# A change to a kernel

A Trainium2 kernel in Tile for eight cores. Each change is traced through the code before it is run; then its result is given, and at the end why.

## The reference

~~~python
import math
import jax, jax.numpy as jnp
from jax import lax
import numpy as np
D_MODEL = 1024
BATCH = 1
SEQ = 2048
DEPTH = 1
MIX_WIDTH = D_MODEL
SB_WIDTH = D_MODEL // 2
SB_HEADS = 8
SB_HEAD_DIM = SB_WIDTH // SB_HEADS
POOL_WIDTH = MIX_WIDTH - SB_WIDTH
POOL_WINDOWS = (2, 4, 8, 16)
POOL_GROUPS = len(POOL_WINDOWS)
POOL_GROUP_DIM = POOL_WIDTH // POOL_GROUPS
IN_WIDTH = 3 * SB_WIDTH + POOL_WIDTH
D_FF = -(-8 * D_MODEL // (3 * 256)) * 256
Q_BLOCK = 128
N_MOD = 6
EPS = 1e-6
kernel_name = "hybrid_stickbreak_pool_block"
def rmsnorm(x, g):
    xf = x.astype(jnp.float32)
    y = xf * lax.rsqrt(jnp.mean(xf * xf, axis=-1, keepdims=True) + EPS)
    return (y * g.astype(jnp.float32)).astype(x.dtype)
def stick_breaking_attention(q, k, v):
    S = q.shape[2]
    inv_sqrt = 1.0 / math.sqrt(q.shape[-1])
    outs = []
    for i in range(S // Q_BLOCK):
        L = (i + 1) * Q_BLOCK
        qb = q[:, :, i * Q_BLOCK:L].astype(jnp.float32)
        kb = k[:, :, :L].astype(jnp.float32)
        vb = v[:, :, :L].astype(jnp.float32)
        z = jnp.einsum('bhqd,bhkd->bhqk', qb, kb) * inv_sqrt
        t_idx = i * Q_BLOCK + jnp.arange(Q_BLOCK)[:, None]
        s_idx = jnp.arange(L)[None, :]
        mask = s_idx < t_idx
        log1m = jnp.where(mask, -jax.nn.softplus(z), 0.0)
        after = lax.cumsum(log1m, axis=3, reverse=True) - log1m
        logw = jax.nn.log_sigmoid(z) + after
        w = jnp.where(mask, jnp.exp(jnp.where(mask, logw, 0.0)), 0.0)
        outs.append(jnp.einsum('bhqk,bhkd->bhqd', w, vb))
    return jnp.concatenate(outs, axis=2).astype(v.dtype)
def pooling_mixer(u, w_pool, pool_scale):
    B, S, P = u.shape
    uf = u.astype(jnp.float32)
    cs = jnp.concatenate([jnp.zeros((B, 1, P), jnp.float32), jnp.cumsum(uf, axis=1)], axis=1)
    t = jnp.arange(S)
    parts = []
    for g, win in enumerate(POOL_WINDOWS):
        sl = slice(g * POOL_GROUP_DIM, (g + 1) * POOL_GROUP_DIM)
        lo = jnp.maximum(t + 1 - win, 0)
        cnt = (t + 1 - lo).astype(jnp.float32)
        csg = cs[..., sl]
        mean = (csg[:, 1:] - csg[:, lo]) / cnt[None, :, None]
        parts.append(mean - uf[..., sl])
    pooled = jnp.stack(parts, axis=2)
    y = jnp.einsum('bsgc,gcd->bsgd', pooled, w_pool.astype(jnp.float32)).reshape(B, S, P)
    return (y * pool_scale.astype(jnp.float32)).astype(u.dtype)
def setup_float32(seed: int = 0) -> dict:
    key = jax.random.key(0)
    ks = jax.random.split(key, 16)
    f32 = jnp.float32
    def nrm(k, shape, fan_in):
        return jax.random.normal(k, shape, f32) * fan_in ** -0.5
    def gain(k):
        return 1.0 + 0.05 * jax.random.normal(k, (DEPTH, D_MODEL), f32)
    return {
        "x": jax.random.normal(ks[0], (BATCH, SEQ, D_MODEL), f32),
        "c": jax.random.normal(ks[1], (BATCH, D_MODEL), f32),
        "w_cond": nrm(ks[2], (DEPTH, D_MODEL, N_MOD * D_MODEL), D_MODEL),
        "b_cond": 0.01 * jax.random.normal(ks[3], (DEPTH, N_MOD * D_MODEL), f32),
        "g_mix_pre": gain(ks[4]),
        "g_mix_post": gain(ks[5]),
        "w_in": nrm(ks[6], (DEPTH, D_MODEL, IN_WIDTH), D_MODEL),
        "w_pool": nrm(ks[7], (DEPTH, POOL_GROUPS, POOL_GROUP_DIM, POOL_GROUP_DIM), POOL_GROUP_DIM),
        "pool_scale": 1.0 + 0.1 * jax.random.normal(ks[8], (DEPTH, POOL_WIDTH), f32),
        "w_out": nrm(ks[9], (DEPTH, MIX_WIDTH, D_MODEL), MIX_WIDTH),
        "g_ffn_pre": gain(ks[10]),
        "g_ffn_post": gain(ks[11]),
        "w_gate": nrm(ks[12], (DEPTH, D_MODEL, D_FF), D_MODEL),
        "w_up": nrm(ks[13], (DEPTH, D_MODEL, D_FF), D_MODEL),
        "w_down": nrm(ks[14], (DEPTH, D_FF, D_MODEL), D_FF),
    }
def reference_float32(x, c, w_cond, b_cond, g_mix_pre, g_mix_post, w_in, w_pool, pool_scale,
              w_out, g_ffn_pre, g_ffn_post, w_gate, w_up, w_down):
    B, S, D = x.shape
    for l in range(DEPTH):
        mod = jax.nn.silu(c) @ w_cond[l] + b_cond[l]
        shift_m, scale_m, gate_m, shift_f, scale_f, gate_f = [
            m[:, None, :] for m in jnp.split(mod, N_MOD, axis=-1)]
        h = rmsnorm(x, g_mix_pre[l]) * (1.0 + scale_m) + shift_m
        proj = h @ w_in[l]
        q, k, v, u = jnp.split(proj, [SB_WIDTH, 2 * SB_WIDTH, 3 * SB_WIDTH], axis=-1)
        to_heads = lambda a: a.reshape(B, S, SB_HEADS, SB_HEAD_DIM).transpose(0, 2, 1, 3)
        attn = stick_breaking_attention(to_heads(q), to_heads(k), to_heads(v))
        attn = attn.transpose(0, 2, 1, 3).reshape(B, S, SB_WIDTH)
        pool = pooling_mixer(u, w_pool[l], pool_scale[l])
        mix = jnp.concatenate([attn, pool], axis=-1) @ w_out[l]
        x = x + gate_m * rmsnorm(mix, g_mix_post[l])
        h = rmsnorm(x, g_ffn_pre[l]) * (1.0 + scale_f) + shift_f
        f = (jax.nn.silu(h @ w_gate[l]) * (h @ w_up[l])) @ w_down[l]
        x = x + gate_f * rmsnorm(f, g_ffn_post[l])
    return x
_drawn_inputs = setup_float32
def setup_float32(seed=0):
    import zlib
    import numpy as np
    out = dict(_drawn_inputs(seed))
    spreads = {}
    factors = {'b_cond': 3.724}
    for name, (base, spread) in spreads.items():
        noise = np.random.default_rng([zlib.crc32(name.encode()), seed]).standard_normal(out[name].shape)
        drawn = base * np.exp(spread * noise) if base else spread * noise
        out[name] = __import__('jax').numpy.asarray(drawn.astype(out[name].dtype))
    for name, factor in factors.items():
        out[name] = (out[name] * factor).astype(out[name].dtype)
    return out
def setup_inputs():
    return {k: jnp.asarray(v).astype(jnp.bfloat16) for k, v in setup_float32(0).items()}
def reference(**inputs):
    out = reference_float32(**{k: v.astype(jnp.float32) for k, v in inputs.items()})
    return jax.tree.map(lambda v: v.astype(jnp.bfloat16), out)
~~~

## The kernel

This version passes the check below.

~~~python
import numpy as np
import ml_dtypes
from concourse import mybir
import concourse.bass as bass
from concourse.masks import make_identity
from concourse.libnrt import PhysicalAddress, get_dma_mask_from_physical, logical_to_physical_core_id
A = mybir.AluOpType
F = mybir.ActivationFunctionType
AX = mybir.AxisListType
BF = mybir.dt.bfloat16
F32 = mybir.dt.float32
EPS = 1e-6
WINS = (2, 4, 8, 16)
NFF = 22
NKT = 8
def input_shard_spec():
    eight = ("core_a", "core_b", "hbm")
    return {"w_cond": (None, eight, None), "c": (None, eight)}
def _bands():
    main = np.zeros((8, 2, 128, 4, 128), np.float32)
    halo = np.zeros((8, 3, 128, 4, 128), np.float32)
    j = np.arange(128)
    for r in range(8):
        for c in range(2):
            t = c * 1024 + r * 128 + j
            for g, win in enumerate(WINS):
                cnt = np.minimum(t + 1, win).astype(np.float32)
                for i in range(128):
                    main[r, c, i, g] = np.where((i <= j) & (i > j - win), 1.0 / cnt, 0.0) - (i == j)
                for p in range(16):
                    row = np.where(p - 16 > j - win, 1.0 / cnt, 0.0)
                    if r > 0:
                        halo[r, c, (r - 1) * 16 + p, g] = row
                    elif c == 1:
                        halo[r, 2, 7 * 16 + p, g] = row
    t = np.concatenate([main, halo], axis=1).transpose(0, 2, 1, 3, 4).reshape(1024, 5 * 512)
    return np.ascontiguousarray(t.astype(ml_dtypes.bfloat16))
def kernel(tc, ins, outs):
    with tc.manual_schedule(engines={mybir.EngineType.PE, mybir.EngineType.Activation, mybir.EngineType.DVE, mybir.EngineType.Pool, mybir.EngineType.SP}):
        _body(tc, ins, outs)
def _body(tc, ins, outs):
    nc = tc.nc
    G = [list(range(8))]
    out = outs[0]
    x = ins["x"]
    w_in = ins["w_in"]
    bands_d = nc.inline_tensor(_bands(), name="bands")
    A2A = dict(rearrange="R p S f -> S p R f")
    AG = dict(repeat="R p f -> S p R f")
    HAL = dict(repeat="R p c f -> S (R p) c f")
    def coll(dsts, srcs, pats):
        with tc.collective(replica_groups=G, shared_outs=dsts, sems=1) as cc:
            yield
            n = 0
            for d, src, pat in zip(dsts, srcs, pats):
                n += cc.remote_dma_broadcast_einops(d, src, remote_sem=cc.sems[0], **pat)
            cc.wait_inc(cc.sems[0], n, acquire=dsts)
        yield
    with tc.sbuf_pool(name="sb", bufs=1) as sb, tc.psum_pool(name="ps", bufs=1) as ps:
        def pd():
            return ps.tile([128, 512], F32, name="d", bufs=2)
        def pg():
            return ps.tile([128, 512], F32, name="g", bufs=2)
        def pz():
            return ps.tile([128, 512], F32, name="z", bufs=2)
        def pt():
            return ps.tile([128, 512], BF, name="t", bufs=1)
        def pat():
            return ps.tile([128, 512], BF, name="avb", tag="av", bufs=1)
        def pa():
            return ps.tile([128, 512], F32, name="av", tag="av", bufs=1)
        regA = sb.tile([128, 22528], BF, name="regA")
        win_t = regA[:, 0:16384].rearrange("p (k f) -> p k f", k=8)
        wc_t = regA[:, 16384:22528]
        wup = regA[:].rearrange("p (k f) -> p k f", k=8)
        wgate_t = sb.tile([128, 22528], BF, name="wgate")
        wgate = wgate_t[:].rearrange("p (k f) -> p k f", k=8)
        wout = sb.tile([128, 8, 1024], BF, name="wout")
        wpool = sb.tile([128, 4, 128], BF, name="wpool")
        xs = sb.tile([128, 2, 1024], BF, name="xs")
        band = sb.tile([128, 5, 4, 128], BF, name="band", tag="bx", bufs=1)
        ident = sb.tile([128, 128], BF, name="ident")
        onesb = sb.tile([128, 128], BF, name="onesb")
        onesf = sb.tile([128, 1], F32, name="onesf")
        nhalf = sb.tile([128, 1], F32, name="nhalf")
        maskb = sb.tile([128, 128], BF, name="maskb")
        ccol = sb.tile([128, 1], BF, name="ccol")
        vrow = sb.tile([128, 128], BF, name="vrow")
        vcol = sb.tile([128, 128], F32, name="vcol")
        rcv = [sb.tile([128, 8, 192], BF, name=f"rcv{c}") for c in range(2)]
        kk = sb.tile([128, 2048], BF, name="kk")
        us = sb.tile([128, 2, 512], BF, name="us")
        hal = sb.tile([128, 2, 512], BF, name="hal")
        jk = sb.tile([128, 512], BF, name="jk")
        mods = sb.tile([128, 48], F32, name="mods")
        acol = sb.tile([128, 2, 8], F32, name="acol")
        sc = sb.tile([128, 1], BF, name="sc")
        sg0 = sb.tile([128, 1], F32, name="sg0")
        nc.vector.memset(nhalf[:], -0.5)
        nc.scalar.activation(sg0[:], nhalf[:], F.Sigmoid)
        nc.vector.memset(onesb[:], 1.0)
        nc.vector.memset(onesf[:], 1.0)
        nc.vector.memset(vrow[:], 0.0)
        nc.vector.memset(us[:, 0], 0.0)
        make_identity(nc, ident[:])
        wrm = pd()
        def warm(n):
            for _ in range(n):
                nc.tensor.matmul(wrm[:], lhsT=onesb[:], rhs=us[:, 0], start=True, stop=True)
        warm(10)
        nc.sync.dma_start(out=ccol[:], in_=ins["c"][0, :].rearrange("(p o) -> p o", o=1))
        nc.sync.dma_start(out=wc_t[:, 0:1024], in_=ins["w_cond"][0, :, 0:1024])
        nc.sync.dma_start(out=wc_t[:, 1024:2048], in_=ins["w_cond"][0, :, 1024:2048])
        pid = nc.sync.partition_id()
        nc.sync.dma_start(out=xs[:, 0], in_=x[0, bass.ds(pid * 128, 128), :])
        nc.scalar.dma_start(out=vrow[0:48, :], in_=ins["b_cond"][0, :].rearrange("(r f) -> r f", f=128))
        for i, n in enumerate(("g_mix_pre", "g_mix_post", "g_ffn_pre", "g_ffn_post")):
            nc.scalar.dma_start(out=vrow[48 + 8 * i:56 + 8 * i, :], in_=ins[n][0, :].rearrange("(r f) -> r f", f=128))
        nc.scalar.dma_start(out=vrow[80:84, :], in_=ins["pool_scale"][0, :].rearrange("(r f) -> r f", f=128))
        def load_win(k):
            nc.sync.dma_start(out=win_t[:, k, 0:1536], in_=w_in[0, k * 128:(k + 1) * 128, 0:1536])
        load_win(0)
        def ms_tile():
            return sb.tile([128, 1], F32, name="ms", bufs=4)
        def rstd_a(ms):
            t = sb.tile([128, 1], F32, name="rt", bufs=2)
            if len(ms) == 1:
                nc.vector.tensor_scalar(t[:], ms[0], EPS, None, A.add)
            else:
                nc.vector.tensor_scalar(t[:], ms[0], ms[1], EPS, A.add, A.add)
            return t
        def rstd_b(t):
            r = sb.tile([128, 1], F32, name="rr", bufs=2)
            nc.gpsimd.tensor_tensor(r[:], t[:], nhalf[:], A.pow)
            return r
        def transp8(src_bf, alt=False):
            tps = [pt(), ps.tile([128, 512], BF, name="db", tag="d", bufs=2) if alt else pat()]
            for k in range(8):
                nc.tensor.transpose(tps[k // 4][:, (k % 4) * 128:(k % 4 + 1) * 128], src_bf[:, k * 128:(k + 1) * 128], ident[:])
            return tps
        def evac_mod(tps, a, sh):
            hT = sb.tile([128, 8, 128], BF, name="hT", bufs=2)
            for k in range(4):
                nc.scalar.activation(hT[:, k], tps[0][:, k * 128:(k + 1) * 128], F.Identity, bias=sh[:, k:k + 1], scale=a[:, k:k + 1])
                j = k + 4
                nc.vector.tensor_scalar(hT[:, j], tps[1][:, k * 128:(k + 1) * 128], a[:, j:j + 1], sh[:, j:j + 1], A.mult, A.add)
            return hT
        nc.scalar.activation(sg0[:], ccol[:], F.Sigmoid)
        nc.vector.tensor_tensor(sc[:], ccol[:], sg0[:], A.mult)
        def mod_mm(lo, hi, tile):
            for j in range(lo, hi):
                nc.tensor.matmul(tile[:, j - lo:j - lo + 1], lhsT=wc_t[:, j * 128:(j + 1) * 128], rhs=sc[:], start=True, stop=True)
        def mod_fin(lo, hi, mg):
            nc.vector.tensor_reduce(mods[:, lo:hi], mg[:].rearrange("p r f -> p f r"), AX.X, A.add)
            nc.vector.tensor_tensor(mods[:, lo:hi], mods[:, lo:hi], vcol[:, lo:hi], A.add)
        pm = pa()
        mod_mm(0, 16, pm)
        warm(4)
        msa = sb.tile([128, 16], F32, name="msa")
        mga = sb.tile([128, 8, 16], F32, name="mga")
        nc.vector.tensor_copy(msa[:], pm[:, 0:16])
        nc.vector.tensor_copy(win_t[:, 1, 0:1], msa[:, 0:1])
        load_win(1)
        nc.sync.dma_start(out=xs[:, 1], in_=x[0, bass.ds(pid * 128 + 1024, 128), :])
        for k in range(2, 8):
            load_win(k)
        def load_u(k):
            nc.sync.dma_start(out=win_t[:, k, 1536:2048], in_=w_in[0, k * 128:(k + 1) * 128, 1536:2048])
        for k in range(4):
            load_u(k)
        xns = []
        def x_chain(c):
            ms = [ms_tile(), ms_tile()]
            for h in range(2):
                nc.scalar.activation(jk[:], xs[:, c, h * 512:(h + 1) * 512], F.Square, scale=1.0 / 32, accum_out=ms[h][:])
            r = rstd_b(rstd_a([ms[0][:], ms[1][:]]))
            xn = sb.tile([128, 1024], BF, name="xn", bufs=1)
            nc.vector.tensor_scalar(xn[:], xs[:, c], r[:], None, A.mult)
            xns.append(xn)
        g0 = coll([mga[:]], [msa[:]], [AG])
        next(g0)
        next(g0)
        x_chain(0)
        for _ in g0:
            pass
        e1src = [[None], [None]]
        e1 = [coll([rcv[c][:]], e1src[c], [A2A]) for c in range(2)]
        next(e1[0])
        vtb = ps.tile([128, 512], BF, name="vtb", tag="g", bufs=2)
        nc.tensor.transpose(vtb[:, 0:128], vrow[:], ident[:])
        nc.vector.tensor_copy(vcol[:], vtb[:, 0:128])
        tp0 = transp8(xns[0])
        warm(3)
        mod_fin(0, 16, mga)
        nc.vector.scalar_tensor_tensor(acol[:, 0], mods[:, 8:16], 1.0, vcol[:, 48:56], A.add, A.mult)
        hT0 = evac_mod(tp0, acol[:, 0], mods[:, 0:8])
        x_chain(1)
        nc.gpsimd.memset(maskb[:], 0.0)
        nc.gpsimd.affine_select(maskb[:], maskb[:], [[-1, 128]], A.is_gt, -1e30, base=0, channel_multiplier=1)
        nc.gpsimd.memset(kk[64:128, :], 0.0)
        NM = 3
        mbuf = [sb.tile([128, 513], F32, name=f"m{i}") for i in range(NM)]
        pbuf = [sb.tile([128, 513], F32, name=f"P{i}") for i in range(4)]
        for i in range(NM):
            nc.vector.memset(mbuf[i][:, 512:513], 1.0)
        def proj_units(c, hT, mk):
            qp, kp = mk(), mk()
            vp = pg()
            for k in range(8):
                for h in range(8):
                    t = (qp, kp)[h // 4]
                    nc.tensor.matmul(t[:, (h % 4) * 128:(h % 4 + 1) * 128], lhsT=win_t[:, k, h * 128:(h + 1) * 128],
                                     rhs=hT[:, k], start=(k == 0 and h % 4 == 0), stop=(k == 7), skip_group_check=True)
                nc.tensor.matmul(vp[:], lhsT=hT[:, k], rhs=win_t[:, k, 1024:1536], start=(k == 0), stop=(k == 7))
                yield
            snd = sb.tile([128, 2048], BF, name="snd", tag="scr", bufs=1)[:, 0:1536].rearrange("p (h f) -> p h f", h=8)
            sv = snd.rearrange("p (a b) f -> p b a f", b=2)
            for b in range(2):
                nc.scalar.copy(sv[0:64, b, :, 0:128], qp[64 * b:64 * b + 64, :].rearrange("p (a t) -> p a t", a=4))
                nc.vector.tensor_copy(sv[64:128, b, :, 0:128], kp[64 * b:64 * b + 64, :].rearrange("p (a t) -> p a t", a=4))
            nc.scalar.copy(snd[:, :, 128:192], vp[:].rearrange("p (h f) -> p h f", h=8))
            if c == 0:
                nc.vector.memset(wc_t[:, 2048:2049], 0.0)
            e1src[c][0] = snd
            for _ in e1[c]:
                pass
            yield
        def copy_k(c):
            nc.vector.tensor_copy(kk[0:64, c * 1024:(c + 1) * 1024].rearrange("p (r t) -> p r t", r=8), rcv[c][64:128, :, 0:128])
        def u_units(hTs):
            for c in range(2):
                up = pg()
                for k in range(8):
                    nc.tensor.matmul(up[:], lhsT=hTs[c][:, k], rhs=win_t[:, k, 1536:2048], start=(k == 0), stop=(k == 7))
                    if k % 2 == 1:
                        yield
                nc.scalar.copy(us[:, c], up[:])
            yield
        gg = []
        msb = sb.tile([128, 32], F32, name="msb")
        mgb = sb.tile([128, 8, 32], F32, name="mgb")
        xb = coll([mgb[:], hal[:]], [msb[:], us[112:128, :, :]], [AG, HAL])
        def mods_b1():
            pm = pg()
            mod_mm(16, 48, pm)
            nc.vector.tensor_copy(msb[:], pm[:, 0:32])
        def mods_b2():
            mod_fin(16, 48, mgb)
            nc.vector.scalar_tensor_tensor(acol[:, 1], mods[:, 32:40], 1.0, vcol[:, 64:72], A.add, A.mult)
            gcs = []
            for i, (mo, go) in enumerate(((16, 56), (40, 72))):
                gc = sb.tile([128, 8], BF, name=f"gc{i}")
                nc.vector.tensor_tensor(gc[:], mods[:, mo:mo + 8], vcol[:, go:go + 8], A.mult)
                gcs.append(gc)
            yield
            for i in range(2):
                if i == 1:
                    yield "gg0"
                g = sb.tile([128, 1024], BF, name=f"gg{i}")
                for h in range(2):
                    gp = pd()
                    for j in range(4):
                        k = h * 4 + j
                        nc.tensor.matmul(gp[:, j * 128:(j + 1) * 128], lhsT=gcs[i][:, k:k + 1].to_broadcast([128, 128]), rhs=ident[:], start=True, stop=True, skip_group_check=True)
                    nc.scalar.copy(g[:, h * 512:(h + 1) * 512], gp[:])
                gg.append(g)
                yield
        pieces = []
        for tb in range(16):
            L = (tb + 1) * 128
            top = (L - 1) // 512
            for j in range(top, -1, -1):
                lo, hi = j * 512, min(j * 512 + 512, L)
                pieces.append(dict(tb=tb, lo=lo, n=hi - lo, diag=hi == L, first=j == top, last=j == 0))
        NC0 = sum(p["tb"] < 8 for p in pieces)
        NP = len(pieces)
        avt = {}
        def att_z(q):
            p = pieces[q]
            tb, lo, n = p["tb"], p["lo"], p["n"]
            z = pd() if q < 4 else pz()
            nc.tensor.matmul(z[:, 0:n], lhsT=rcv[tb // 8][:, tb % 8, 0:128], rhs=kk[:, lo:lo + n], start=True, stop=not p["diag"], skip_group_check=True)
            if p["diag"]:
                nc.tensor.matmul(z[:, n - 128:n], lhsT=ident[:], rhs=maskb[:], start=False, stop=True, skip_group_check=True)
            nc.scalar.activation(mbuf[q % NM][:, 512 - n:512], z[:, 0:n], F.Sigmoid, scale=-0.125)
        def att_scan(q):
            p = pieces[q]
            n = p["n"]
            m = mbuf[q % NM]
            P = pbuf[q % 4]
            o = 512 - n
            nc.vector.tensor_tensor_scan(P[:, o:513][:, ::-1], m[:, o:513][:, ::-1], onesf[:].to_broadcast([128, n + 1]),
                                         1.0 if p["first"] else pieces[q - 1]["carry"], A.mult, A.mult)
            p["carry"] = P[:, o:o + 1]
        def att_sub(q):
            p = pieces[q]
            n = p["n"]
            P = pbuf[q % 4]
            o = 512 - n
            p["w"] = w = sb.tile([128, 512], BF, name="w", bufs=5)
            eng = nc.gpsimd
            eng.tensor_tensor(w[:, 0:n], P[:, o + 1:513], P[:, o:512], A.subtract)
        def att_T(q):
            p = pieces[q]
            n = p["n"]
            tp = pt()
            for b in range(n // 128):
                nc.tensor.transpose(tp[:, b * 128:(b + 1) * 128], p["w"][:, b * 128:(b + 1) * 128], ident[:])
            p["wT"] = wT = sb.tile([128, 512], BF, name="wT", bufs=3)
            nc.scalar.copy(wT[:, 0:n], tp[:, 0:n])
        def att_av(q):
            p = pieces[q]
            tb, lo, n = p["tb"], p["lo"], p["n"]
            c, i = tb // 8, tb % 8
            if c not in avt:
                avt[c] = pa()
            for b in range(n // 128):
                sblk = lo // 128 + b
                nc.tensor.matmul(avt[c][:, i * 64:(i + 1) * 64], lhsT=p["wT"][:, b * 128:(b + 1) * 128],
                                 rhs=rcv[sblk // 8][:, sblk % 8, 128:192],
                                 start=(p["first"] and b == 0), stop=(p["last"] and b == n // 128 - 1), skip_group_check=True)
        LT, LA = 4, 5
        snd2s = {}
        rcv2s = [sb.tile([128, 8, 64], BF, name=f"rcv2{c}") for c in range(2)]
        e2src = [[None], [None]]
        e2 = [coll([rcv2s[c][:]], e2src[c], [A2A]) for c in range(2)]
        def att_done(c):
            snd2s[c] = sb.tile([128, 8, 64], BF, name="snd2", bufs=1)
            nc.scalar.copy(snd2s[c][:].rearrange("p i f -> p (i f)"), avt[c][:])
            e2src[c][0] = snd2s[c][:]
            for _ in e2[c]:
                pass
        def att_steps():
            for s in range(NP + LA):
                if s < NP:
                    att_z(s)
                if 0 <= s - 1 < NP:
                    att_scan(s - 1)
                if 0 <= s - 2 < NP:
                    att_sub(s - 2)
                yield s, 0
                if 0 <= s - LA < NP:
                    att_av(s - LA)
                    if s - LA == NC0 - 1:
                        att_done(0)
                    if s - LA == NP - 1:
                        att_done(1)
                if 0 <= s - LT < NP:
                    att_T(s - LT)
                yield s, 1
        def pool_units(c, mixT):
            pp = pg()
            for g in range(4):
                gs = slice(g * 128, (g + 1) * 128)
                nc.tensor.matmul(pp[:, gs], lhsT=us[:, c, gs], rhs=band[:, c, g], start=True, stop=False, skip_group_check=True)
                if c == 0:
                    nc.tensor.matmul(pp[:, gs], lhsT=hal[:, 0, gs], rhs=band[:, 2, g], start=False, stop=True, skip_group_check=True)
                else:
                    nc.tensor.matmul(pp[:, gs], lhsT=hal[:, 1, gs], rhs=band[:, 3, g], start=False, stop=False, skip_group_check=True)
                    nc.tensor.matmul(pp[:, gs], lhsT=hal[:, 0, gs], rhs=band[:, 4, g], start=False, stop=True, skip_group_check=True)
            pl = sb.tile([128, 512], BF, name="pl", bufs=1)
            nc.scalar.copy(pl[:], pp[:])
            yield
            py = pg()
            for g in range(4):
                gs = slice(g * 128, (g + 1) * 128)
                nc.tensor.matmul(py[:, gs], lhsT=wpool[:, g], rhs=pl[:, gs], start=True, stop=True, skip_group_check=True)
            for g in range(4):
                gs = slice(g * 128, (g + 1) * 128)
                nc.scalar.activation(mixT[:, 4 + g], py[:, gs], F.Copy, scale=vcol[:, 80 + g:81 + g])
            yield
        res = {}
        mixTs = [sb.tile([128, 8, 128], BF, name=f"mixT{c}") for c in range(2)]
        def mixer_units(c):
            mixT = mixTs[c]
            mx = [pg(), pg()] if c == 0 else [pz(), pz()]
            def mm(ks):
                for k in ks:
                    for h in range(2):
                        nc.tensor.matmul(mx[h][:], lhsT=mixT[:, k], rhs=wout[:, k, h * 512:(h + 1) * 512],
                                         start=(k == 4), stop=(k == 3))
            mm((4, 5))
            yield
            mm((6, 7))
            rcv2 = rcv2s[c]
            tp = pt()
            for k in range(4):
                nc.tensor.transpose(tp[:, k * 128:(k + 1) * 128], rcv2[:, 2 * k:2 * k + 2, :].rearrange("p a f -> p (a f)"), ident[:])
            nc.scalar.copy(mixT[:, 0:4].rearrange("p k t -> p (k t)"), tp[:, 0:512])
            yield
            mm((0, 1))
            mm((2, 3))
            x1 = sb.tile([128, 1024], F32, name="x10") if c == 0 else sb.tile([128, 1280], F32, name="x11", tag="bx", bufs=1)[:, 0:1024]
            ms = [ms_tile(), ms_tile()]
            for h in range(2):
                hs = slice(h * 512, (h + 1) * 512)
                nc.scalar.activation(jk[:], mx[h][:], F.Square, scale=1.0 / 32, accum_out=ms[h][:])
            yield
            nc.vector.tensor_tensor(x1[:, 0:512], mx[0][:], gg[0][:, 0:512], A.mult)
            yield
            r = rstd_b(rstd_a([ms[0][:], ms[1][:]]))
            nc.vector.tensor_tensor(x1[:, 512:1024], mx[1][:], gg[0][:, 512:1024], A.mult)
            yield
            ms2 = [ms_tile(), ms_tile()]
            for h in range(2):
                hs = slice(h * 512, (h + 1) * 512)
                nc.vector.scalar_tensor_tensor(x1[:, hs], x1[:, hs], r[:], xs[:, c, hs], A.mult, A.add)
                nc.scalar.activation(jk[:], x1[:, hs], F.Square, scale=1.0 / 32, accum_out=ms2[h][:])
                yield
            yield
            r2 = rstd_b(rstd_a([ms2[0][:], ms2[1][:]]))
            yield
            xn = sb.tile([128, 1024], BF, name="xn", bufs=1)
            for h in range(2):
                hs = slice(h * 512, (h + 1) * 512)
                nc.scalar.activation(xn[:, hs], x1[:, hs], F.Copy, scale=r2[:])
            yield
            res[c] = (x1, xn)
            yield
        def ffn_units(c):
            x1, xn = res[c]
            h2T = evac_mod(transp8(xn, alt=True), acol[:, 1], mods[:, 24:32])
            if c == 1:
                nc.scalar.activation(sg0[:], nhalf[:], F.Silu)
            yield
            hff = sb.tile([128, NFF, 128], BF, name="hff", bufs=1)
            for j in range(NFF // 2):
                gu = pg()
                for k in range(8):
                    for q in range(4):
                        W = wgate if q < 2 else wup
                        f = (2 * j + q % 2) * 128
                        nc.tensor.matmul(gu[:, q * 128:(q + 1) * 128], lhsT=W[:, k, f:f + 128], rhs=h2T[:, k],
                                         start=(k == 0 and q == 0), stop=(k == 7), skip_group_check=True)
                    if k % 2 == 1 and k < 7:
                        yield
                sg = sb.tile([128, 256], F32, name="sg", bufs=2)
                if c == 0:
                    nc.scalar.activation(sg[:], gu[:, 0:256], F.Sigmoid)
                    nc.vector.tensor_tensor(sg[:], sg[:], gu[:, 0:256], A.mult)
                else:
                    nc.scalar.activation(sg[:], gu[:, 0:256], F.Silu)
                nc.vector.tensor_tensor(hff[:, 2 * j:2 * j + 2].rearrange("p a t -> p (a t)"), sg[:], gu[:, 256:512], A.mult)
                yield
            gu_done[0] = 1
            dn = [pd(), pd()]
            for f in range(NFF):
                wd = wd_tiles.pop(0)
                for h in range(2):
                    nc.tensor.matmul(dn[h][:], lhsT=hff[:, f], rhs=wd[:, h * 512:(h + 1) * 512],
                                     start=(f == 0), stop=(f == NFF - 1))
                yield
            scr = sb.tile([128, 1024], F32, name="scr", tag="scr", bufs=1)
            ms = [ms_tile(), ms_tile()]
            for h in range(2):
                nc.scalar.activation(jk[:], dn[h][:], F.Square, scale=1.0 / 32, accum_out=ms[h][:])
            hs = slice(512, 1024)
            nc.vector.tensor_tensor(scr[:, hs], dn[1][:], gg[1][:, hs], A.mult)
            r = rstd_b(rstd_a([ms[0][:], ms[1][:]]))
            yield
            hs = slice(0, 512)
            nc.vector.tensor_tensor(scr[:, hs], dn[0][:], gg[1][:, hs], A.mult)
            yield
            for q in range(4):
                qs = slice(q * 256, (q + 1) * 256)
                nc.vector.scalar_tensor_tensor(xs[:, c, qs], scr[:, qs], r[:], x1[:, qs], A.mult, A.add)
            yield
        gat0 = tc.dram_tile([1024, 1024], BF, name="gat0")
        def gather(c):
            np_ = 1 if c == 0 else 4
            if c == 0:
                dsts = [gat0[:]]
                dst = lambda i, r: gat0[r * 128:(r + 1) * 128, :]
            else:
                ga = wgate_t[:, 0:8192].rearrange("p (i r f) -> p i r f", i=4, r=8)
                dsts = [ga[:, i] for i in range(4)]
                dst = lambda i, r: ga[:, i, r]
            w = 1024 // np_
            with tc.collective(replica_groups=G, shared_outs=dsts, sems=np_ + 1) as cc:
                yield
                if c == 0:
                    passed = cc.remote_sem_update_broadcast(cc.sems[1]).ins
                for arm in tc.SwitchCoreId([mybir.EngineType.Pool], n=128):
                    rank = arm.logical % 8
                    base = arm.logical - rank
                    phys = [logical_to_physical_core_id(base + r, arm.node_id_4, trn_type="TRN2") for r in range(8)]
                    masks = [get_dma_mask_from_physical(p, phys[0]) for p in phys]
                    to = PhysicalAddress.from_phys(phys[0], node_id=arm.node_id_4)
                    for i in range(np_):
                        cc.remote_dma(dst(i, rank), xs[:, c, i * w:(i + 1) * w], remote_sem=cc.sems[i], pid=to.pnc, routing_id=to.rid, dma_engine_mask=masks[rank])
                    if rank == 0:
                        for i in range(np_):
                            cc.wait_inc(cc.sems[i], sum(m.bit_count() for m in masks), acquire=[dsts[i]])
                if c == 0:
                    cc.wait_inc(cc.sems[1], passed.remote_sem_inc(), acquire=dsts)
            if c == 0:
                with tc.If(pid == 0):
                    for h in range(4):
                        nc.sync.dma_start(out=out[0, h * 256:(h + 1) * 256, :], in_=gat0[h * 256:(h + 1) * 256, :])
            else:
                for i in range(4):
                    eng = nc.scalar if i % 2 else nc.sync
                    eng.dma_start(out=out[0, 1024:2048, i * w:(i + 1) * w].rearrange("(r p) f -> p r f", p=128), in_=ga[:, i])
            yield
        def take(g, n=1):
            v = None
            for _ in range(n):
                try:
                    v = next(g)
                except StopIteration:
                    return "end"
            return v
        def drain(g):
            while take(g) != "end":
                pass
        p0 = proj_units(0, hT0, pd)
        take(p0, 2)
        hT1 = evac_mod(transp8(xns[1]), acol[:, 0], mods[:, 0:8])
        p1 = proj_units(1, hT1, pz)
        take(p0, 3)
        take(p1)
        take(p0, 2)
        take(p1)
        take(p0)
        take(p0)
        next(e1[1])
        take(p1, 4)
        for lo in range(2048, 6144, 352):
            hi = min(lo + 352, 6144)
            nc.sync.dma_start(out=wc_t[:, lo:hi], in_=ins["w_cond"][0, :, lo:hi])
        for k in range(4, 8):
            load_u(k)
        for q in range(5):
            nc.sync.dma_start(out=band[:, q].rearrange("p g f -> p (g f)"), in_=bands_d[bass.ds(pid * 128, 128), q * 512:(q + 1) * 512])
        nc.sync.dma_start(out=wpool[:], in_=ins["w_pool"][0].rearrange("g k d -> k g d"))
        for k in range(8):
            for lo, hi in ((0, 352), (352, 704), (704, 1024)):
                nc.sync.dma_start(out=wout[:, k, lo:hi], in_=ins["w_out"][0, k * 128:(k + 1) * 128, lo:hi])
        drain(p0)
        copy_k(0)
        wd_tiles = []
        gu_done = [0]
        def ffn_loads():
            for lo in range(0, 2816, 352):
                kn = 1 if lo < 1056 else 2
                for W, nm in ((wgate, "w_gate"), (wup, "w_up")):
                    for k in range(0, 8, kn):
                        nc.sync.dma_start(out=W[:, k:k + kn, lo:lo + 352],
                                          in_=ins[nm][0, k * 128:(k + kn) * 128, lo:lo + 352].rearrange("(k p) f -> p k f", p=128))
        def down_loads(c):
            for f in range(NFF):
                if c == 1 and f < 8:
                    wd = wout[:, f]
                else:
                    wdt = sb.tile([128, 1024], BF, name="wd", bufs=9)
                    wd = wdt[:]
                nc.sync.dma_start(out=wd, in_=ins["w_down"][0, f * 128:(f + 1) * 128, :])
                wd_tiles.append(wd)
        u = u_units([hT0, hT1])
        m0 = mixer_units(0)
        mb = None
        f0 = None
        for s, half in att_steps():
            if half == 0:
                if s >= 19 and f0 is None:
                    if take(m0) == "end":
                        f0 = ffn_units(0)
                if f0 is not None:
                    take(f0)
                continue
            if s < 2:
                take(p1)
            elif s == 3:
                take(p1)
            elif s == 4:
                drain(p1)
            elif s == 2:
                mods_b1()
            if 3 <= s < 9:
                take(u, 2)
            if s == 9:
                next(xb)
            elif s == 10:
                copy_k(1)
            elif s == 11:
                drain(u)
                for _ in xb:
                    pass
                ffn_loads()
                down_loads(0)
            elif s == 14:
                mb = mods_b2()
                take(mb)
                next(e2[0])
            elif s == 15:
                drain(pool_units(0, mixTs[0]))
            elif s == 16:
                while take(mb) != "gg0":
                    pass
            elif s == 28:
                drain(mb)
            elif s == 32:
                drain(pool_units(1, mixTs[1]))
            elif s >= 19 and f0 is None:
                if take(m0) == "end":
                    f0 = ffn_units(0)
            if s == NP - 2:
                next(e2[1])
            if f0 is not None:
                take(f0)
        m1 = mixer_units(1)
        for _ in range(2):
            take(m1)
            take(f0)
        take(f0, 3)
        take(m1)
        take(f0, 2)
        while take(m1) != "end":
            take(f0, 1)
        down_loads(1)
        drain(f0)
        g0 = gather(0)
        take(g0)
        f1 = ffn_units(1)
        take(f1, 2)
        drain(g0)
        g1 = gather(1)
        gu_done[0] = 0
        while gu_done[0] == 0:
            take(f1)
        take(f1, 3)
        take(g1)
        drain(f1)
        drain(g1)
~~~

## The check

Each version is built for the chip and then run in the instruction-level simulator with its race detector on. The run must end, and the outputs must be finite and agree with the reference within bounds. A version can fail by a data race, a semaphore race, a deadlock, NaN or inf, wrong values, a read of memory that it has not written, or a refusal by the build. The simulator fills memory that was never written with NaN and refuses most reads of bytes that still belong to an earlier tile. Tile gives a tile its slot at its first write; tiles of one tag take their slots in the order in which the code first writes them, while other ready work may be reordered; a deadlock over slots is found when the kernel is built. The race detector takes semaphore waits and drains, with what follows from them, as order. Queue order serves between TensorE's matmuls and transposes, except in the row-tile case below; on another engine it does not order a compute instruction's write after an earlier compute instruction's read, whatever the distance. It also counts as data races, when nothing orders them, two engines on one PSUM bank and 32-partition quadrant, reads included; two matmuls from different row tiles of one tiling mode into one bank and quadrant; and two Pool instructions in which different Q7 cores both read or both write the same 16 partitions, the cores being counted from each operand's start partition. A wait on an engine's compute instruction covers its earlier compute instructions. Most reads of SBUF or PSUM bytes last written under another tensor's name are refused, padding included.

## Change 1, to the kernel above

~~~diff
--- before.py
+++ after.py
@@ -47,7 +47,7 @@
     bands_d = nc.inline_tensor(_bands(), name="bands")
     A2A = dict(rearrange="R p S f -> S p R f")
     AG = dict(repeat="R p f -> S p R f")
-    HAL = dict(repeat="R p c f -> S (R p) c f")
+    HAL = dict(repeat="R p f -> S (R p) f")
     def coll(dsts, srcs, pats):
         with tc.collective(replica_groups=G, shared_outs=dsts, sems=1) as cc:
             yield
@@ -87,10 +87,11 @@
         ccol = sb.tile([128, 1], BF, name="ccol")
         vrow = sb.tile([128, 128], BF, name="vrow")
         vcol = sb.tile([128, 128], F32, name="vcol")
-        rcv = [sb.tile([128, 8, 192], BF, name=f"rcv{c}") for c in range(2)]
+        rcvs = sb.tile([128, 3072], BF, name="rcvs")
+        rcv = [rcvs[:, c * 1536:(c + 1) * 1536].rearrange("p (r f) -> p r f", r=8) for c in range(2)]
         kk = sb.tile([128, 2048], BF, name="kk")
-        us = sb.tile([128, 2, 512], BF, name="us")
-        hal = sb.tile([128, 2, 512], BF, name="hal")
+        us = [sb.tile([128, 512], BF, name=f"us{c}") for c in range(2)]
+        hal = [sb.tile([128, 512], BF, name=f"hal{c}") for c in range(2)]
         jk = sb.tile([128, 512], BF, name="jk")
         mods = sb.tile([128, 48], F32, name="mods")
         acol = sb.tile([128, 2, 8], F32, name="acol")
@@ -101,12 +102,12 @@
         nc.vector.memset(onesb[:], 1.0)
         nc.vector.memset(onesf[:], 1.0)
         nc.vector.memset(vrow[:], 0.0)
-        nc.vector.memset(us[:, 0], 0.0)
+        nc.vector.memset(us[0][:], 0.0)
         make_identity(nc, ident[:])
         wrm = pd()
         def warm(n):
             for _ in range(n):
-                nc.tensor.matmul(wrm[:], lhsT=onesb[:], rhs=us[:, 0], start=True, stop=True)
+                nc.tensor.matmul(wrm[:], lhsT=onesb[:], rhs=us[0][:], start=True, stop=True)
         warm(10)
         nc.sync.dma_start(out=ccol[:], in_=ins["c"][0, :].rearrange("(p o) -> p o", o=1))
         nc.sync.dma_start(out=wc_t[:, 0:1024], in_=ins["w_cond"][0, :, 0:1024])
@@ -222,28 +223,32 @@
             if c == 0:
                 nc.vector.memset(wc_t[:, 2048:2049], 0.0)
             e1src[c][0] = snd
+            if c == 1:
+                yield
             for _ in e1[c]:
                 pass
             yield
         def copy_k(c):
             nc.vector.tensor_copy(kk[0:64, c * 1024:(c + 1) * 1024].rearrange("p (r t) -> p r t", r=8), rcv[c][64:128, :, 0:128])
-        def u_units(hTs):
-            for c in range(2):
-                up = pg()
-                for k in range(8):
-                    nc.tensor.matmul(up[:], lhsT=hTs[c][:, k], rhs=win_t[:, k, 1536:2048], start=(k == 0), stop=(k == 7))
-                    if k % 2 == 1:
-                        yield
-                nc.scalar.copy(us[:, c], up[:])
+        def u_units(c, hT):
+            up = pg()
+            for k in range(8):
+                nc.tensor.matmul(up[:], lhsT=hT[:, k], rhs=win_t[:, k, 1536:2048], start=(k == 0), stop=(k == 7))
+                if k % 2 == 1:
+                    yield
+            nc.scalar.copy(us[c][:], up[:])
             yield
         gg = []
         msb = sb.tile([128, 32], F32, name="msb")
         mgb = sb.tile([128, 8, 32], F32, name="mgb")
-        xb = coll([mgb[:], hal[:]], [msb[:], us[112:128, :, :]], [AG, HAL])
+        xb = coll([mgb[:], hal[0][:]], [msb[:], us[0][112:128, :]], [AG, HAL])
+        yb = coll([hal[1][:]], [us[1][112:128, :]], [HAL])
         def mods_b1():
             pm = pg()
             mod_mm(16, 48, pm)
-            nc.vector.tensor_copy(msb[:], pm[:, 0:32])
+            yield
+            nc.scalar.copy(msb[:], pm[:, 0:32])
+            yield
         def mods_b2():
             mod_fin(16, 48, mgb)
             nc.vector.scalar_tensor_tensor(acol[:, 1], mods[:, 32:40], 1.0, vcol[:, 64:72], A.add, A.mult)
@@ -352,12 +357,12 @@
             pp = pg()
             for g in range(4):
                 gs = slice(g * 128, (g + 1) * 128)
-                nc.tensor.matmul(pp[:, gs], lhsT=us[:, c, gs], rhs=band[:, c, g], start=True, stop=False, skip_group_check=True)
+                nc.tensor.matmul(pp[:, gs], lhsT=us[c][:, gs], rhs=band[:, c, g], start=True, stop=False, skip_group_check=True)
                 if c == 0:
-                    nc.tensor.matmul(pp[:, gs], lhsT=hal[:, 0, gs], rhs=band[:, 2, g], start=False, stop=True, skip_group_check=True)
+                    nc.tensor.matmul(pp[:, gs], lhsT=hal[0][:, gs], rhs=band[:, 2, g], start=False, stop=True, skip_group_check=True)
                 else:
-                    nc.tensor.matmul(pp[:, gs], lhsT=hal[:, 1, gs], rhs=band[:, 3, g], start=False, stop=False, skip_group_check=True)
-                    nc.tensor.matmul(pp[:, gs], lhsT=hal[:, 0, gs], rhs=band[:, 4, g], start=False, stop=True, skip_group_check=True)
+                    nc.tensor.matmul(pp[:, gs], lhsT=hal[1][:, gs], rhs=band[:, 3, g], start=False, stop=False, skip_group_check=True)
+                    nc.tensor.matmul(pp[:, gs], lhsT=hal[0][:, gs], rhs=band[:, 4, g], start=False, stop=True, skip_group_check=True)
             pl = sb.tile([128, 512], BF, name="pl", bufs=1)
             nc.scalar.copy(pl[:], pp[:])
             yield
@@ -373,7 +378,7 @@
         mixTs = [sb.tile([128, 8, 128], BF, name=f"mixT{c}") for c in range(2)]
         def mixer_units(c):
             mixT = mixTs[c]
-            mx = [pg(), pg()] if c == 0 else [pz(), pz()]
+            mx = [pd(), pd()] if c == 0 else [pz(), pz()]
             def mm(ks):
                 for k in ks:
                     for h in range(2):
@@ -382,6 +387,7 @@
             mm((4, 5))
             yield
             mm((6, 7))
+            yield
             rcv2 = rcv2s[c]
             tp = pt()
             for k in range(4):
@@ -419,11 +425,14 @@
             yield
         def ffn_units(c):
             x1, xn = res[c]
-            h2T = evac_mod(transp8(xn, alt=True), acol[:, 1], mods[:, 24:32])
+            h2T = evac_mod(transp8(xn, alt=(c == 0)), acol[:, 1], mods[:, 24:32])
             if c == 1:
                 nc.scalar.activation(sg0[:], nhalf[:], F.Silu)
             yield
-            hff = sb.tile([128, NFF, 128], BF, name="hff", bufs=1)
+            if c == 0:
+                hff = sb.tile([128, NFF, 128], BF, name="hff")
+            else:
+                hff = rcvs[:, 0:NFF * 128].rearrange("p (f t) -> p f t", f=NFF)
             for j in range(NFF // 2):
                 gu = pg()
                 for k in range(8):
@@ -453,13 +462,10 @@
             scr = sb.tile([128, 1024], F32, name="scr", tag="scr", bufs=1)
             ms = [ms_tile(), ms_tile()]
             for h in range(2):
-                nc.scalar.activation(jk[:], dn[h][:], F.Square, scale=1.0 / 32, accum_out=ms[h][:])
-            hs = slice(512, 1024)
-            nc.vector.tensor_tensor(scr[:, hs], dn[1][:], gg[1][:, hs], A.mult)
+                g = 1 - h
+                nc.scalar.activation(jk[:], dn[g][:], F.Square, scale=1.0 / 32, accum_out=ms[g][:])
+                nc.vector.tensor_tensor(scr[:, h * 512:(h + 1) * 512], dn[h][:], gg[1][:, h * 512:(h + 1) * 512], A.mult)
             r = rstd_b(rstd_a([ms[0][:], ms[1][:]]))
-            yield
-            hs = slice(0, 512)
-            nc.vector.tensor_tensor(scr[:, hs], dn[0][:], gg[1][:, hs], A.mult)
             yield
             for q in range(4):
                 qs = slice(q * 256, (q + 1) * 256)
@@ -547,8 +553,8 @@
                     for k in range(0, 8, kn):
                         nc.sync.dma_start(out=W[:, k:k + kn, lo:lo + 352],
                                           in_=ins[nm][0, k * 128:(k + kn) * 128, lo:lo + 352].rearrange("(k p) f -> p k f", p=128))
-        def down_loads(c):
-            for f in range(NFF):
+        def down_loads(c, fs=range(NFF)):
+            for f in fs:
                 if c == 1 and f < 8:
                     wd = wout[:, f]
                 else:
@@ -556,76 +562,63 @@
                     wd = wdt[:]
                 nc.sync.dma_start(out=wd, in_=ins["w_down"][0, f * 128:(f + 1) * 128, :])
                 wd_tiles.append(wd)
-        u = u_units([hT0, hT1])
+        u0, u1 = u_units(0, hT0), u_units(1, hT1)
+        b1 = mods_b1()
         m0 = mixer_units(0)
-        mb = None
+        mb = mods_b2()
         f0 = None
+        plan = {
+            0: lambda: take(p1),
+            1: lambda: take(p1),
+            2: lambda: (take(p1), take(u0, 2)),
+            3: lambda: take(u0, 2),
+            4: lambda: (drain(p1), take(b1)),
+            5: lambda: (drain(u0), take(b1)),
+            7: lambda: next(xb),
+            9: lambda: (drain(xb), ffn_loads(), down_loads(0)),
+            10: lambda: copy_k(1),
+            12: lambda: take(mb),
+            13: lambda: next(e2[0]),
+            14: lambda: drain(pool_units(0, mixTs[0])),
+            15: lambda: [None for _ in iter(lambda: take(mb), "gg0")],
+            17: lambda: take(u1, 2),
+            18: lambda: take(u1, 3),
+            21: lambda: next(yb),
+            22: lambda: drain(yb),
+            34: lambda: drain(mb),
+            36: lambda: drain(pool_units(1, mixTs[1])),
+            NP - 2: lambda: next(e2[1]),
+        }
         for s, half in att_steps():
-            if half == 0:
-                if s >= 19 and f0 is None:
-                    if take(m0) == "end":
-                        f0 = ffn_units(0)
-                if f0 is not None:
-                    take(f0)
-                continue
-            if s < 2:
-                take(p1)
-            elif s == 3:
-                take(p1)
-            elif s == 4:
-                drain(p1)
-            elif s == 2:
-                mods_b1()
-            if 3 <= s < 9:
-                take(u, 2)
-            if s == 9:
-                next(xb)
-            elif s == 10:
-                copy_k(1)
-            elif s == 11:
-                drain(u)
-                for _ in xb:
-                    pass
-                ffn_loads()
-                down_loads(0)
-            elif s == 14:
-                mb = mods_b2()
-                take(mb)
-                next(e2[0])
-            elif s == 15:
-                drain(pool_units(0, mixTs[0]))
-            elif s == 16:
-                while take(mb) != "gg0":
-                    pass
-            elif s == 28:
-                drain(mb)
-            elif s == 32:
-                drain(pool_units(1, mixTs[1]))
-            elif s >= 19 and f0 is None:
+            if half == 1 and s in plan:
+                plan[s]()
+            if s >= 19 - (1 - half) and f0 is None:
                 if take(m0) == "end":
                     f0 = ffn_units(0)
-            if s == NP - 2:
-                next(e2[1])
             if f0 is not None:
                 take(f0)
         m1 = mixer_units(1)
-        for _ in range(2):
+        for n in (2, 3, 2, 1):
             take(m1)
-            take(f0)
-        take(f0, 3)
-        take(m1)
-        take(f0, 2)
+            take(f0, n)
         while take(m1) != "end":
             take(f0, 1)
-        down_loads(1)
-        drain(f0)
+        down_loads(1, range(8))
+        while gu_done[0] == 0:
+            take(f0)
+        f1 = ffn_units(1)
+        while True:
+            take(f1)
+            if take(f0) == "end":
+                break
         g0 = gather(0)
         take(g0)
-        f1 = ffn_units(1)
+        take(f1, 3)
+        drain(g0)
+        down_loads(1, range(8, NFF))
+        gu_done[0] = 0
         take(f1, 2)
-        drain(g0)
         g1 = gather(1)
-        gu_done[0] = 0
         while gu_done[0] == 0:
             take(f1)
         take(f1, 3)
~~~

### Trace

1. Hunks in order.
- `HAL` loses its `c` axis.
- `rcv[0]`, `rcv[1]` become views of one tile `rcvs` [128, 3072]; `us` and `hal` split into two [128, 512] tiles each.
- The warm-up reads `us[0]`.
- `proj_units` gains a yield for c == 1 before the `e1[1]` exchange.
- `u_units` takes one chunk; `xb` sends `us[0]`, and a new `yb` sends `us[1]`; `mods_b1` becomes a generator whose copy is on ScalarE.
- `pool_units` uses the split tiles. `mixer_units(0)` takes tag "d" instead of "g" and gains a yield.
- `ffn_units`: c = 1 transposes through "av", and its `hff` is a view of `rcvs`; the tail's squares and products are reordered.
- `down_loads` takes a range; the step loop becomes a `plan` table; the tail is reordered.

2. Halo and shapes. `us[0][112:128, :]` is [16, 512]; "R p f -> S (R p) f" gives 8*16 = 128 partitions by 512, the shape of `hal[0]`. `us[0]` is written by `nc.scalar.copy(us[c][:], up[:])` in u0, drained at s=5. The exchange runs in `drain(xb)` at s=9, after `msb` is written at s=5. This closes.

3. `rcvs`. The size is 3072 bf16 against two tiles of 1536, so space is equal. `hff` needs 22*128 = 2816 columns, which fits. Could f1 write `hff` over data that attention still reads? The last `att_av` is at s = 39+5 = 44, and f1 starts after the loop, after m1 has ended. Both use tile `rcvs`, so the write after read is tracked within one tile, and peers' writes to it ended with `e1[1]` at s=4. This closes.

4. p1 takes. Before the loop there are 1+1+4 = 6. At s=0 and s=1 the count reaches 8, which ends the k loop. At s=2 the ninth take evacuates qp, kp and vp and stops at the new yield. At s=4 `drain(p1)` runs the exchange. Does anything need `rcv[1]` sooner? Pieces 0 to 11 belong to tb < 8 (4 + 8), so piece 12 is first, in `att_z(12)` at s=12. `copy_k(1)` is at s=10. The "z" slots are also free: `att_z(4)` is the first `pz()` user, and p1's two were evacuated at s=2. This closes.

5. Tag "g" slots. At s=2 vp is evacuated before `take(u0, 2)`. At s=4 `take(b1)` opens `pm` while u0's `up` is open: two tiles in two slots. At s=5 both are read out. pp and py at s=14 and u1's `up` at s=17 follow. At s=36 one `gu` and one `pp` share the two slots. No cycle is seen.

6. Tag "d" slots. The gate tiles at s=15 are evacuated. m0 starts at (18, half 0) and takes the slots for `mx`. Its yields number 12, so by one take per half it ends at (24, half 1); its last PSUM read is its sixth take, near s=21. f0's "db" comes at 24 and the second gate's tiles at s=34. f0's `dn` opens after 1 + 44 takes, past the 41 available in the loop. This closes. `mb`: the take at s=12 stops at the first yield, and s=15 iterates past a None to "gg0", so `gg[0]` exists before m0 reads it.

7. Which weights does u1 read? The plan has `9: lambda: (drain(xb), ffn_loads(), down_loads(0))` and `17: lambda: take(u1, 2)`, `18: lambda: take(u1, 3)`. u1 is taken nowhere else, and a generator body issues nothing before its first take. So the matmuls `rhs=win_t[:, k, 1536:2048]` for chunk 1 are written after `ffn_loads()`.

8. Do those bytes overlap the loads? `win_t = regA[:, 0:16384]` with k rows of 2048, so u1 reads columns 1536:2048 for k=0, 7680:8192 for k=3, and 15872:16384 for k=7. `wup = regA[:]` with k rows of 2816. `ffn_loads` runs lo over 0, 352, ..., 2464, all k, so every column 0:22528 of `regA` is rewritten. Column 1536 is then k=0, f=1536 of `w_up`; column 7680 is k=2, f=2048; column 15872 is k=5, f=1792. All of u1's slice is replaced.

9. Could u1 still see the old data? `load_u` is issued once per k before the loop and never again. The former code had `drain(u)` ahead of `ffn_loads()` at s=11, so both chunks' reads preceded the overwrite. Now the loads come earlier in the program, so tracking makes the later matmuls wait for them as a read after write. The order is therefore defined, and there is no race. Both views belong to the one tile `regA`, written in full, so no refusal of a read follows. The numbers read are finite `w_up` entries.

10. Consequence. `us[1]` becomes h times unrelated columns of `w_up`. It goes through `pool_units(1)` into `mixT` blocks 4 to 7 of chunk 1, half of the mixer's contraction width, and its halo rows go out through `yb`. For rows 1024 to 2047 the pool part is random relative to the reference, at similar scale, since `w_in` and `w_up` share fan-in scaling. After the mixer's norm and gate it changes the residual by an amount far above rounding.

11. Does u1's wait on the loads hang? Those DMAs need win_t reads (projections ended by s=2, u0 by s=3), wc reads (`mod_mm` at s=4) and nothing from u1. They precede `down_loads(0)` on the SP queue, whose tenth load waits for a "wd" slot freed by f0's down phase. So they finish without it. No cycle is formed.

12. Tail. `gu_done` becomes 1 when f0 starts its down phase; f0 then has about 24 takes left, so f1 gets about 24 + 3 before the reset to 0, fewer than its 45 takes to the down phase. `wd_tiles` holds f0's 22 first, then the eight in `wout`, then 14 more appended before f1's down phase. The order is right. `wout` is rewritten after m1 has issued its reads.

13. Tail norm. For h=0 ScalarE reads `dn[1]` and VectorE reads `dn[0]`; for h=1 they swap. Each is its own bank, and same-bank pairs of two engines are ordered by Tile. All of `scr` and both `ms` are written before use. The `msb` copy by ScalarE from PSUM to SBUF is legal.

14. Weighing. Slots, collectives, aliases and takes close. One fault is certain on every schedule: u1's matmuls follow the overwrite of `win_t` by `w_up`. It is ordered, finite and in bounds, so the run should finish with the second half of the sequence far from the reference. Forecast: wrong values.

Verdict before the run: it gives wrong values (chance of passing: 3 in 100).

### Result

The version gave wrong values.

~~~text
AssertionError: relative error 3.832727e-01 > 2e-2
assert 0.38327269820656684 < 0.02
~~~

## Trying a fix

Steps 7 to 10 found it: the relative error of 3.832727e-01 against 2e-2 is `us[1]` computed from `w_up` columns. A repair must put all five `u1` takes ahead of `ffn_loads()` at s=9; moving them leaves the early weight loads in place.

~~~diff
--- before.py
+++ after.py
@@ -575,5 +575,7 @@
             4: lambda: (drain(p1), take(b1)),
             5: lambda: (drain(u0), take(b1)),
+            6: lambda: take(u1, 2),
             7: lambda: next(xb),
+            8: lambda: take(u1, 3),
             9: lambda: (drain(xb), ffn_loads(), down_loads(0)),
             10: lambda: copy_k(1),
@@ -582,6 +584,4 @@
             14: lambda: drain(pool_units(0, mixTs[0])),
             15: lambda: [None for _ in iter(lambda: take(mb), "gg0")],
-            17: lambda: take(u1, 2),
-            18: lambda: take(u1, 3),
             21: lambda: next(yb),
             22: lambda: drain(yb),
~~~

Four takes issue the eight `win_t` matmuls and the fifth copies `us[1]`, so every read of the slice precedes the loads, which then wait for it. `pm` and u0's `up` are read out at s=5, leaving both "g" slots free. The `load_u` DMAs precede the loop, so no cycle arises, and `yb` still runs at s=21. The remaining risk is a second fault in the reordered tail that the wrong values hid; the trace found none, so a pass is likely. Chance of passing: 91 in 100.

The patched version passed the check.

The pass confirms that all five `u1` takes ahead of `ffn_loads()` remove the wrong values in the simulator; the patched version was not run on a chip. The patch cures the fault. It gives up the change's later place for u1 at s=17 and s=18, while `yb` stays at s=21. The try's "must put all five" was too strict: only the first four takes read `win_t`, and the fifth only copies `up` into `us[1]`, so it could stand after the loads. The loads could also move instead: `ffn_loads()` and `down_loads(0)` written after u1's fourth take.

## Why change 1 failed

The rule comes from the code: one tile under two views holds what was last written in program order. Tile orders u1's late matmuls after the loads as a read after a write, so nothing races. Before the change, `drain(u)` stood ahead of `ffn_loads()` at s=11 and protected both chunks. A chip would compute the same wrong product, since the error lies in the program's order; not run.

The trace in hindsight. Steps 7 to 9 decided it, and they hold. One count in step 12 proves false. f1 starts only after m1 has ended, when f0 has had 41 + 8 + 8 = 57 takes, so f0 has 13 takes left and f1 gets 13 + 3 = 16 before the reset, not 24 + 3; 16 is still below 45, so the step's conclusion stands. In step 6, "one take per half" is inexact: the condition `s >= 19 - (1 - half)` skips (18, half 1), and only with that skip does m0 end at (24, half 1). Step 10's size of error was an estimate, and the failing run bears it out. The simulator pass of the patched version, which keeps the `rcvs` view for `hff`, the "d" slots for `mx`, the split halo exchange and the new tail, supports the conclusions of steps 2 to 6, 12 and 13 for the simulator only. In that version u1 takes its "g" slot at s=6, so the slot use of step 5 with `up` at s=17 was not shown by this pass.

To carry over. When a change delays a read or brings a write forward, compare the read's place in the program with every later refill of the same bytes, through whichever view it is written. Automatic ordering keeps the program order of conflicting accesses to one tile, so a reader written after the refill gets the new bytes without any race report.
